# A change to a kernel

A Trainium2 kernel in raw Bass. Each change is traced through the code before it is run; then its result is given, and at the end why.

## The inputs

From the reference program:

~~~python
D_MODEL = 1024
BATCH = 1
SEQ = 1024
DEPTH = 1
DEC_BATCH = 8
DEC_SEQ = 8
PAST_LEN = 1024
PAGE_SIZE = 128
MIX_W = D_MODEL
ATTN_W = MIX_W // 2
POOL_W = MIX_W - ATTN_W
HEAD_DIM = 64
N_HEADS = ATTN_W // HEAD_DIM
N_KV_HEADS = 2
HEADS_PER_KV = N_HEADS // N_KV_HEADS
SCALE = HEAD_DIM ** -0.5
ROT_DIM = HEAD_DIM // 4
ROPE_THETA = 500000.0
CMP_LEN = 32
CMP_STRIDE = 16
CMP_HID = HEAD_DIM
SEL_BLOCK = 64
SEL_TOPN = 16
WINDOW = 512
Q_BLOCK = 128
FORCE_BONUS = 1000.0
POOL_WINDOWS = (2, 4, 8, 16)
N_POOL_GROUPS = len(POOL_WINDOWS)
POOL_CH = POOL_W // N_POOL_GROUPS
POOL_HIST = max(POOL_WINDOWS) - 1
N_MEM = 256
MEM_HEADS = 4
MEM_HEAD_DIM = 128
MEM_W = MEM_HEADS * MEM_HEAD_DIM
D_FF = 4 * D_MODEL
EPS = 1e-6
KV_W = 2 * N_KV_HEADS * HEAD_DIM
IN_SPLITS = (ATTN_W, ATTN_W + KV_W, ATTN_W + 2 * KV_W, ATTN_W + 3 * KV_W, ATTN_W + 3 * KV_W + 3 * N_HEADS)
N_IN = ATTN_W + 3 * KV_W + 3 * N_HEADS + POOL_W
kernel_name = 'nsa_pool_hybrid_decode_step'
~~~

The reference program's inputs, by name, type and shape:

~~~text
x_prompt: float32 [1, 1024, 1024]
x_sample: float32 [8, 8, 1024]
cache_cmp_kv: float32 [1, 80, 128, 2, 2, 64]
cache_sel_kv: float32 [1, 80, 128, 2, 2, 64]
cache_win_kv: float32 [1, 8, 512, 2, 2, 64]
state_pool: float32 [1, 8, 15, 512]
cache_mem_kv: float32 [1, 8, 256, 2, 4, 128]
page_table: int32 [8, 8]
mem_prompt: float32 [1, 256, 1024]
w_in: float32 [1, 1024, 1816]
pe_cmp: float32 [1, 2, 32, 64]
w_cmp1: float32 [1, 2, 2048, 64]
w_cmp2: float32 [1, 2, 64, 64]
w_pool: float32 [1, 4, 128, 128]
g_attn_out: float32 [1, 512]
pool_scale: float32 [1, 512]
w_out: float32 [1, 1024, 1024]
g_norm1: float32 [1, 1024]
g_norm2: float32 [1, 1024]
g_mem: float32 [1, 1024]
w_mq: float32 [1, 1024, 512]
w_mkv: float32 [1, 1024, 1024]
w_mo: float32 [1, 512, 1024]
g_norm3: float32 [1, 1024]
w_up: float32 [1, 1024, 4096]
w_down: float32 [1, 4096, 1024]
g_final: float32 [1024]
~~~

## The kernel

This version passes the check below. Parts that the changes do not touch are left out, as marked.

~~~python
from contextlib import ExitStack
import numpy as np
import concourse.bass as bass
from concourse import mybir
F32 = mybir.dt.float32
F32R = mybir.dt.float32r
I32 = mybir.dt.int32
ALU = mybir.AluOpType
ACT = mybir.ActivationFunctionType
AX = mybir.AxisListType
P = 128
DM = 1024
SEQ = 1024
DB, DT = 8, 8
PAST = 1024
PAGE = 128
# ... lines 17 to 26 left out
NCMP = NCH - 1
# ... lines 28 to 31 left out
HIST = 15
EPS = 1e-6
NT = SEQ // P + 1
# ... lines 35 to 37 left out
def rows_of(i):
    return P if i < NT - 1 else DB * DT
# ... lines 40 to 47 left out
    def sem(self, name):
        s = self.nc.alloc_semaphore(f"{self.tag}_{name}")
        self.sems.append(s)
        return s
# ... lines 52 to 57 left out
        self.eng, self.sem, self.n = eng, sem, 0
# ... lines 59 to 62 left out
def project(nc, tag, tiles, x_of, gain, weight, width, y, store, s_st, t, ident, rope=None, table=None, wait_stores=True, ahead=None):
    n_grp = -(-width // 512)
    step = -(-width // n_grp // 4) * 4
    groups = [(a, min(a + step, width)) for a in range(0, width, step)]
    RAW = 4
    with ExitStack() as ctx:
        ph = Phase(nc, ctx, tag)
# ... lines 70 to 73 left out
        junk = ph.sb("junk", [P, DM])
# ... lines 75 to 77 left out
        stat = ph.sb("stat", [P, 4, NT])
        acc = [[ph.ps(f"acc{b}{g}", [P, 512]) for g in range(len(groups))] for b in range(2)]
# ... lines 80 to 92 left out
        s_sum = ph.sem("squares_summed")
        s_ms = ph.sem("mean_square_made")
        s_sd = ph.sem("root_taken")
# ... lines 96 to 108 left out
        with nc.Block() as block:
# ... lines 110 to 144 left out
            def _(act):
                act.dma_start(gT[:, :], gain.rearrange("(c p) -> p c", p=P),
                              allow_slow_non_contiguous=True).then_inc(s_g, 16)
                def square_sum(j):
# ... lines 149 to 155 left out
                    nc.scalar.activation(junk[0:r, :], x_t[0:r, j % 2, :], ACT.Square,
                                         accum_out=stat[0:r, 0, j:j + 1]).then_inc(s_sum, 1)
# ... lines 158 to 185 left out
            def _(dve):
# ... lines 187 to 196 left out
                def rotate(chain, j, i, r):
                    q = y[0:r, i, C_Q:C_Q + AW].rearrange("p (h d) -> p h d", d=HD)
                    k = y[0:r, i, C_KS:C_KS + 2 * KVW].rearrange("p (b u g d) -> p b u g d", b=2, u=2, g=NG)[:, :, 0]
                    for part in range(2):
# ... lines 201 to 218 left out
                        last = nc.vector.tensor_tensor(o2, tt[2], tt[3], ALU.add)
# ... lines 220 to 241 left out
                for j, i in enumerate(tiles):
# ... lines 243 to 247 left out
                    for g, (a, b) in enumerate(groups):
                        if g % 2 == 0:
                            dve.wait_ge(s_mm, ng * j + g + 1)
                            nc.vector.tensor_copy(y[0:r, i, a:b], acc[j % 2][g][0:r, 0:b - a]).then_inc(s_yv, 1)
# ... lines 252 to 257 left out
            def _(pe):
# ... lines 259 to 271 left out
                for j, i in enumerate(tiles):
# ... lines 273 to 280 left out
                    if j:
                        order = [(g, c) for g in range(ng) for c in range(KC)]
                    else:
                        order = [(g, c) for c in range(KC) for g in range(ng)]
# ... lines 285 to 294 left out
def pool_branch(nc, t, ident, x_of, mT, y_new, w_raw, s_w, s_pool, p_pool, s_st):
# ... lines 296 to 300 left out
    with ExitStack() as ctx:
        ph = Phase(nc, ctx, "pool")
# ... lines 303 to 307 left out
        junk = ph.sb("junk", [P, DM])
        gT = ph.sb("gT", [P, KC])
        stat = ph.sb("stat", [P, 4, NT])
# ... lines 311 to 315 left out
        acc = [ph.ps(f"acc{k}", [P, 512]) for k in range(4)]
# ... lines 317 to 323 left out
        s_sum = ph.sem("squares_summed")
        s_ms = ph.sem("mean_square_made")
        s_sd = ph.sem("root_taken")
# ... lines 327 to 348 left out
        groups = [3, 2, 1, 0]
# ... lines 350 to 352 left out
        with nc.Block() as block:
            @block.sync
            def _(sp):
# ... lines 356 to 361 left out
                sp.dma_start(s_pool[:, 0:HIST - DT, :], t["state_pool"][0, :, DT:HIST, :]).then_inc(s_st, 16)
# ... lines 363 to 366 left out
                sp.dma_start(p_pool, y_new[0:HIST, :]).then_inc(s_st, 16)
                for b in range(DB):
                    sp.dma_start(s_pool[b, HIST - DT:HIST, :], y_new[HIST + b * DT:HIST + b * DT + DT, :]
                                 ).then_inc(s_st, 16)
# ... lines 371 to 381 left out
            def _(pe):
# ... lines 383 to 406 left out
                def mix(g):
                    pe.wait_ge(s_d, groups.index(g) + 1)
# ... lines 409 to 449 left out
            def _(act):
                act.dma_start(gT[:, :], t["g_norm1"][0].rearrange("(c p) -> p c", p=P),
                              allow_slow_non_contiguous=True).then_inc(s_g, 16)
                def square_sum(i):
# ... lines 454 to 458 left out
                    if i:
                        act.wait_ge(s_sum, i)
                    nc.scalar.activation(junk[0:r, :], x_t[0:r, i % XS, :], ACT.Square,
                                         accum_out=stat[0:r, 0, i:i + 1]).then_inc(s_sum, 1)
                    act.wait_ge(s_ms, i + 1)
                    nc.scalar.activation(stat[0:r, 2, i:i + 1], stat[0:r, 1, i:i + 1], ACT.Sqrt).then_inc(s_sd, 1)
# ... lines 465 to 538 left out
            def _(dve):
                chain = Chain(dve, s_dve)
                def scale_x(i):
                    r = rows_of(i)
                    dve.wait_ge(s_sum, i + 1)
                    nc.vector.tensor_scalar(stat[0:r, 1, i:i + 1], stat[0:r, 0, i:i + 1], 1.0 / DM, EPS,
                                            ALU.mult, ALU.add).then_inc(s_ms, 1)
                    dve.wait_ge(s_sd, i + 1)
# ... lines 547 to 549 left out
                def lo(i):
                    r = rows_of(i)
                    for h in range(2):
                        dve.wait_ge(s_th, 2 * i + h + 1)
                        at = (slice(None), slice(4 * h, 4 * h + 4), slice(i * P, i * P + r))
# ... lines 555 to 562 left out
                def averages(g):
                    dve.wait_ge(s_ext, unit_no(g, 2))
                    wide = 2 << g
                    cur, m, at = ext[:, g, :], 1, 1
                    while m < wide:
# ... lines 568 to 570 left out
                        cur, m, at = new, 2 * m, at + 1
# ... lines 572 to 574 left out
                    tail = cur[:, p_len:length].rearrange("p (b s) -> p b s", b=DB)[:, :, HIST:seq_len]
# ... lines 576 to 578 left out
                    dve.wait_ge(s_d, groups.index(g) + 1)
# ... lines 580 to 613 left out
class CompressInputs:
    def __init__(self, nc, ctx, t, table):
        ph = Phase(nc, ctx, "cmpin")
# ... lines 617 to 626 left out
    def load_pages(self, eng, q, pages, loaded):
        cache = self.t["cache_cmp_kv"][0].rearrange("n (p r) u g d -> n p (r u g d)", r=2)
        half = PAGE // 2
# ... lines 630 to 646 left out
def compress(nc, t, ident, ahead, o, ck_s, cv_s, ck_hi, ck_lo, cv_p, s_stored, n_stored):
# ... lines 648 to 654 left out
    with ExitStack() as ctx:
        ph = Phase(nc, ctx, "cmp")
# ... lines 657 to 692 left out
        with nc.Block() as block:
# ... lines 694 to 837 left out
            def _(dve):
                chain = Chain(dve, s_dve)
                nc.vector.memset(z[:, :, :, :, :, NCMP:NCH], 0.0)
                def lo(q):
                    v = q // 2
                    n = P // n_j
                    for k in range(4):
# ... lines 845 to 848 left out
                        at = (slice(None), v % 2, slice(None), slice(None), q % 2, slice(k * n, (k + 1) * n))
                        nc.vector.tensor_tensor(rT_lo[at], psT[u % 3][:, :, :].rearrange("p c (m j) -> p c j m", j=n_j),
                                                rT_hi[at].bitcast(F32), ALU.subtract).then_inc(s_rl, 1)
# ... lines 852 to 907 left out
S_COLS = S_CMP0 + NCH
N_MID = PAST // SELB - 2
def sample_attention(nc, t, ident, table, o, yq, q_rot, ck_s, cv_s, aT):
    R = NH * DT
    KV = 4
    with ExitStack() as ctx:
        ph = Phase(nc, ctx, "smp")
# ... lines 915 to 926 left out
        stat = ph.sb("stat", [R, 2, 16])
# ... lines 928 to 982 left out
        with nc.Block() as block:
# ... lines 984 to 1018 left out
            def _(pe):
# ... lines 1020 to 1038 left out
                def scores(b):
# ... lines 1040 to 1043 left out
                    while c < S_COLS:
                        end = min(S_COLS, (c // 512 + 1) * 512, *[x for x in (S_WIN0, S_CMP0) if x > c] or [S_COLS])
# ... lines 1046 to 1096 left out
            def _(act):
# ... lines 1098 to 1101 left out
                def copy_keys(b):
                    for k, members in enumerate(key_sets):
                        act.wait_ge(s_kt, 4 * b + k + 1)
                        c0 = members[0][0]
# ... lines 1106 to 1116 left out
                def cmp_exp(b):
                    st = stat[:, b % 2]
                    act.wait_ge(s_mc, b + 1)
                    nc.scalar.activation(sc[:, b % 2, S_CMP0:S_COLS], sc[:, b % 2, S_CMP0:S_COLS], ACT.Exp,
                                         bias=st[:, 3:4], scale=SCALE, accum_out=st[:, 4:5]).then_inc(s_ec, 1)
# ... lines 1122 to 1124 left out
                for b in range(DB):
                    st = stat[:, b % 2]
                    act.wait_ge(s_m, b + 1)
                    for v, (c0, c1) in enumerate(((0, N_SEL), (S_WIN0, S_CMP0))):
                        nc.scalar.activation(sc[:, b % 2, c0:c1], sc[:, b % 2, c0:c1], ACT.Exp, bias=st[:, 8 + v:9 + v],
                                             scale=SCALE, accum_out=st[:, 10 + v:11 + v]).then_inc(s_e, 1)
# ... lines 1131 to 1149 left out
            def _(dve):
# ... lines 1151 to 1154 left out
                nc.vector.reciprocal(gate_tok[:, :], gate_tok[:, :]).then_inc(s_gt, 1)
# ... lines 1156 to 1163 left out
                def cmp_max(b):
# ... lines 1165 to 1169 left out
                    nc.vector.tensor_tensor(S, flat[:, 0:S_COLS], mask[:, :], ALU.add).then_inc(s_sm, 1)
# ... lines 1171 to 1231 left out
def prompt_attention(nc, t, ident, yq, q_rot, ck_hi, ck_lo, cv_p, aT):
    LAG = 2
    n_tiles = NT - 1
    order = list(range(1, n_tiles)) + [0]
# ... lines 1236 to 1244 left out
    def steps():
# ... lines 1246 to 1248 left out
        for u in range(len(units) + 1):
# ... lines 1250 to 1257 left out
            for hh in range(HPG):
# ... lines 1259 to 1262 left out
                for k in range(4):
# ... lines 1264 to 1270 left out
                    if hh == 0 and k == 0 and u >= 2:
                        yield "drain", (u - 2, 0)
# ... lines 1273 to 1282 left out
        yield "drain", (len(units) - 1, 0)
    def cols_of(i):
        return (i + 1) * P, (min(i, WB - 1) + 1) * P
    with ExitStack() as ctx:
        ph = Phase(nc, ctx, "att")
# ... lines 1288 to 1299 left out
        stat = ph.sb("stat", [P, 2 * HPG, 16])
# ... lines 1301 to 1330 left out
        s_f = ph.sem("factors_made")
# ... lines 1332 to 1346 left out
        for kind, arg in steps():
# ... lines 1348 to 1350 left out
        with nc.Block() as block:
# ... lines 1352 to 1355 left out
            def _(pool):
# ... lines 1357 to 1363 left out
                def double_queries(i):
                    if i != order[0]:
                        pool.wait_ge(s_qt, prep_no((order[order.index(i) - 1], 4)) + 1)
# ... lines 1367 to 1374 left out
                for kind, arg in steps():
# ... lines 1376 to 1379 left out
                    if kind == "scale":
# ... lines 1381 to 1383 left out
                        pool.wait_ge(s_f, n + 1)
# ... lines 1385 to 1387 left out
                        c1 = P_WIN0 + cols_of(i)[1]
# ... lines 1389 to 1393 left out
            def _(pe):
                def product(u, arg):
                    i, g = units[u]
                    c0, branch, kb = key_blocks(u)[arg]
                    n = base[u] + arg
                    last = arg == len(key_blocks(u)) - 1
                    rows = NCMP if branch == 2 else P
# ... lines 1401 to 1413 left out
                for kind, arg in steps():
# ... lines 1415 to 1418 left out
                    if kind == "prep":
                        i, s = arg
                        pe.wait_ge(s_kd if s == 0 else s_qd, i + 1 if s == 0 else order.index(i) + 1)
# ... lines 1422 to 1464 left out
                    elif kind == "block":
                        u, b = arg
                        n = base[u] + b
                        c0, branch, _ = key_blocks(u)[b]
# ... lines 1469 to 1483 left out
            def _(act):
# ... lines 1485 to 1490 left out
                for kind, arg in steps():
# ... lines 1492 to 1503 left out
                    elif kind == "sel exp":
# ... lines 1505 to 1510 left out
                        nc.scalar.activation(prob[:, slot, 0:nsel], flatA[:, a0:a0 + nsel], ACT.Exp, bias=stat[:, slot, 1:2],
                                             accum_out=stat[:, slot, 5:6]).then_inc(s_ea, 1)
                    elif kind == "win exp":
# ... lines 1514 to 1521 left out
                        nc.scalar.activation(prob[:, slot, P_CMP0:P_COLS], flatB[:, b1:b1 + NCH], ACT.Exp,
                                             bias=stat[:, slot, 0:1], accum_out=stat[:, slot, 4:5]).then_inc(s_eb, 1)
# ... lines 1524 to 1529 left out
                    elif kind == "drain":
# ... lines 1531 to 1538 left out
            def _(dve):
# ... lines 1540 to 1543 left out
                nc.vector.reciprocal(flat_gate, flat_gate).then_inc(s_g, 1)
                dve.wait_ge(s_g, 1)
                for kind, arg in steps():
# ... lines 1547 to 1584 left out
                    elif kind == "scale":
# ... lines 1586 to 1593 left out
                        nc.vector.tensor_tensor(st[:, 12:15], st[:, 8:11], gate[:, i, HPG * g + hh, :], ALU.mult
                                                ).then_inc(s_f, 1)
                        dve.wait_ge(s_f, n + 1)
# ... lines 1597 to 1606 left out
                    elif kind == "drain":
# ... lines 1608 to 1613 left out
                        nc.vector.tensor_tensor(dst[HD:P], halves[HD:P, 1], other[HD:P], ALU.add).then_inc(s_od, 1)
def mix_out(nc, t, x_of, aT, mT, x, raw, s_w, s_next, s_pool_stored):
    with ExitStack() as ctx:
        ph = Phase(nc, ctx, "out")
# ... lines 1618 to 1625 left out
        stat = ph.sb("stat", [P, NT, 6])
        acc = [[ph.ps(f"acc{k}{h}", [P, 512]) for h in range(2)] for k in range(2)]
# ... lines 1628 to 1635 left out
        s_ms = ph.sem("mean_squares_made")
        s_sd = ph.sem("roots_taken")
# ... lines 1638 to 1641 left out
        s_y = ph.sem("half_added")
# ... lines 1643 to 1645 left out
        with nc.Block() as block:
# ... lines 1647 to 1667 left out
            def _(pe):
                pe.wait_ge(s_one, 1)
                def sums(j):
                    r = rows_of(j)
                    pe.wait_ge(s_sq, j + 1)
                    if j >= 2:
                        pe.wait_ge(s_ms, j - 1)
# ... lines 1675 to 1680 left out
                for j in range(NT):
                    r = rows_of(j)
                    pe.wait_ge(s_ml, j + 1)
                    if j:
                        order = [(h, c) for h in range(2) for c in range(KC)]
                    else:
                        order = [(h, c) for c in range(KC) for h in range(2)]
                    for h, c in order:
                        if j and c == 0:
                            pe.wait_ge(s_y, 2 * (j - 1) + h + 1)
# ... lines 1691 to 1700 left out
            def _(act):
                def squares(j):
# ... lines 1703 to 1706 left out
                    nc.scalar.activation(sq[:, j % 2, 4:8, 0:r], mT[:, :, cols(j)], ACT.Square).then_inc(s_sq, 1)
# ... lines 1708 to 1718 left out
                for j in range(NT):
# ... lines 1720 to 1723 left out
                    act.wait_ge(s_ms, j + 1)
                    nc.scalar.activation(stat[0:r, j, 2:4], stat[0:r, j, 0:2], ACT.Sqrt).then_inc(s_sd, 1)
            @block.vector
            def _(dve):
# ... lines 1728 to 1749 left out
                for j in range(NT):
# ... lines 1751 to 1755 left out
                    nc.vector.tensor_scalar(stat[0:r, j, 0:2], psN[j % 2][0:r, :], 1.0 / AW, EPS, ALU.mult,
                                            ALU.add).then_inc(s_ms, 1)
                    dve.wait_ge(s_sd, j + 1)
                    chain(nc.vector.reciprocal(stat[0:r, j, 4:6], stat[0:r, j, 2:4]))
                    for h in range(2):
                        xh = x[0:r, j, 512 * h:512 * h + 512]
# ... lines 1762 to 1764 left out
                        nc.vector.scalar_tensor_tensor(xh, acc[1][h][0:r, :], stat[0:r, j, 5:6], xh, ALU.mult,
                                                       ALU.add).then_inc(s_y, 1)
# ... lines 1767 to 1769 left out
        self.g_3 = shared[:, 0:DM]
        self.junk = shared[:, DM:2 * DM]
        self.xs = shared[:, 4 * DM:6 * DM].rearrange("p (k n) -> p k n", k=2)
        self.stat = stat
        self.s_g = nc.alloc_semaphore("mlp_gain_loaded")
def cross_attention(nc, t, ident, o, x, raw, s_raw, mlp_loads, shared, mlp_in):
# ... lines 1776 to 1783 left out
    with ExitStack() as ctx:
        ph = Phase(nc, ctx, "cross")
# ... lines 1786 to 1790 left out
        xs = ph.sb("xs", [P, DM])
        xT_hi = ph.sb("xT_hi", [P, KC, P], F32R)
        xT_lo = ph.sb("xT_lo", [P, KC, P], F32R)
        stat = ph.sb("stat", [P, NT, 4])
# ... lines 1795 to 1826 left out
        s_sum = ph.sem("squares_summed")
        s_ms = ph.sem("mean_square_made")
        s_sd = ph.sem("root_taken")
# ... lines 1830 to 1847 left out
        s_y = ph.sem("products_made")
# ... lines 1849 to 1868 left out
        with nc.Block() as block:
            @block.sync
            def _(sp):
# ... lines 1872 to 1883 left out
                sp.dma_start(mlp_in.g_3, t["g_norm3"].broadcast_to([P, DM])).then_inc(mlp_in.s_g, 16)
# ... lines 1885 to 1888 left out
            def _(pe):
                def x_transposes(p):
# ... lines 1891 to 1896 left out
                    for c in range(KC):
                        m = nc.tensor.transpose(psT[c // 4][:, c % 4, 0:r], xs[0:r, c * P:(c + 1) * P], ident[0:r, 0:r])
                        if c % 4 == 3:
                            m.then_inc(s_tr, 1)
                def q_products(p):
# ... lines 1902 to 1905 left out
                    for c in range(KC):
                        if p == 0:
                            pe.wait_ge(s_lo, c + 1)
                        for n_pass, (a, b) in enumerate(((xT_hi, wq_hi), (xT_hi, wq_lo), (xT_lo, wq_hi))):
# ... lines 1910 to 1918 left out
                def scores(j):
# ... lines 1920 to 1922 left out
                    for h in range(MH):
                        for n_pass, (a, b) in enumerate(((qT_hi, kT_hi), (qT_hi, kT_lo), (qT_lo, kT_hi))):
# ... lines 1925 to 1944 left out
                def back(j, half):
                    r = rows_of(j)
                    pe.wait_ge(s_ol, j + 1)
                    if j + half:
                        pe.wait_ge(s_x, 2 * j + half)
                    if j == 0:
                        pe.wait_ge(s_lo, len(weights))
                    for h in range(MH):
                        for n_pass, (a, b) in enumerate(((oT_hi, wo_hi), (oT_hi, wo_lo), (oT_lo, wo_hi))):
                            m = nc.tensor.matmul(psY[0:r, :], a[:, h, 0:r], b[:, h, 512 * half:512 * half + 512],
                                                 start=(h == 0 and n_pass == 0), stop=(h == MH - 1 and n_pass == 2))
                    m.then_inc(s_y, 1)
# ... lines 1957 to 2018 left out
                for half in range(2):
                    back(i_s, half)
            @block.scalar
            def _(act):
                def norm(p):
# ... lines 2024 to 2027 left out
                    nc.scalar.activation(xs[0:r, :], x[0:r, i, :], ACT.Square,
                                         accum_out=stat[0:r, i, 0:1]).then_inc(s_sum, 1)
                    act.wait_ge(s_ms, p + 1)
                    nc.scalar.activation(stat[0:r, i, 2:3], stat[0:r, i, 1:2], ACT.Sqrt).then_inc(s_sd, 1)
# ... lines 2032 to 2057 left out
                def o_hi(j, r, src):
                    if j:
                        act.wait_ge(s_y, 2 * j)
# ... lines 2061 to 2077 left out
                for j in range(n_prompt):
                    act.wait_ge(s_m, j + 1)
                    for h in range(MH):
                        nc.scalar.activation(prob[:, h, :], psS[:, h, :], ACT.Exp, bias=sm[:, j % 2, 1, h:h + 1],
                                             scale=scale, accum_out=sm[:, j % 2, 2, h:h + 1]).then_inc(s_e, 1)
# ... lines 2083 to 2100 left out
                    nc.scalar.activation(prob_s[:, :], psH[0:R, 0:NMEM], ACT.Exp, bias=sm_s[:, j % 2, 1:2],
                                         scale=scale, accum_out=sm_s[:, j % 2, 2:3]).then_inc(s_se, 1)
                    if j + 3 < NT:
                        x_hi(j + 3)
                def first_squares(i):
# ... lines 2106 to 2108 left out
                    nc.scalar.activation(mlp_in.junk, x[:, i, :], ACT.Square,
                                         accum_out=mlp_in.stat[:, 0, i, 0:1]).then_inc(s_fs, 1)
# ... lines 2111 to 2119 left out
                nc.scalar.activation(mlp_in.stat[:, 0, 0:mlp_in.FIRST, 2], mlp_in.stat[:, 0, 0:mlp_in.FIRST, 1], ACT.Sqrt
                                     ).then_inc(s_fr, 1)
            @block.vector
            def _(dve):
                chain = Chain(dve, s_dve)
                def norm(p):
                    i = tiles[p]
                    r = rows_of(i)
                    dve.wait_ge(s_sum, p + 1)
                    nc.vector.tensor_scalar(stat[0:r, i, 1:2], stat[0:r, i, 0:1], 1.0 / DM, EPS, ALU.mult,
                                            ALU.add).then_inc(s_ms, 1)
                    dve.wait_ge(s_sd, p + 1)
                    chain(nc.vector.reciprocal(stat[0:r, i, 3:4], stat[0:r, i, 2:3]))
                    nc.vector.tensor_scalar(xs[0:r, :], x[0:r, i, :], stat[0:r, i, 3:4], None, ALU.mult).then_inc(s_xn, 1)
# ... lines 2134 to 2143 left out
                def add_y(j, half):
                    r = rows_of(j)
                    dve.wait_ge(s_y, 2 * j + half + 1)
                    xh = x[0:r, j, 512 * half:512 * half + 512]
                    nc.vector.tensor_tensor(xh, psY[0:r, :], xh, ALU.add).then_inc(s_x, 1)
# ... lines 2149 to 2164 left out
                def sample_scale(b):
                    st = sm_s[:, b % 2]
                    dve.wait_ge(s_se, b + 1)
                    chain(nc.vector.reciprocal(st[:, 3:4], st[:, 2:3]))
# ... lines 2169 to 2191 left out
                for j in range(n_prompt):
# ... lines 2193 to 2199 left out
                    chain(nc.vector.reciprocal(sm[:, j % 2, 3, :], sm[:, j % 2, 2, :]))
# ... lines 2201 to 2217 left out
                nc.vector.tensor_scalar(first[:, :, 1], first[:, :, 0], 1.0 / DM, EPS, ALU.mult, ALU.add).then_inc(s_fm, 1)
                o_lo(i_s, r_s, out_s)
                dve.wait_ge(s_fr, 1)
                chain(nc.vector.reciprocal(first[:, :, 3], first[:, :, 2]))
                dve.wait_ge(mlp_in.s_g, 16)
                dve.wait_ge(s_o, n_prompt)
                for i in range(2):
                    nc.vector.scalar_tensor_tensor(mlp_in.xs[:, i, :], x[:, i, :], first[:, i, 3:4], mlp_in.g_3, ALU.mult, ALU.mult)
                add_y(i_s, 0)
                add_y(i_s, 1)
PF = 2
def mlp_raw(raw):
    flat = raw[:, :, :].rearrange("p c n -> p (c n)")
    half = 2 * KC * PF * P
    return (flat[:, 0:half].rearrange("p (k c n) -> p k c n", k=2, c=KC),
            flat[:, half:2 * half].rearrange("p (k a n) -> p k a n", k=2, a=PF))
def mlp_load(eng, t, up_raw, dn_raw, s_r, f, k):
    at = bass.DynSlice(f * P + PF * P * k, PF * P)
    eng.dma_start(up_raw[:, k], t["w_up"][0].rearrange("(c p) n -> p c n", p=P)[:, :, at]).then_inc(s_r[k], 16)
# ... lines 2237 to 2242 stand in the diff
        g_3, xs, junk, stat = mlp_in.g_3, mlp_in.xs, mlp_in.junk, mlp_in.stat
        g_last = ph.sb("g_last", [P, DM])
        xT_hi = ph.sb("xT_hi", [P, 2, KC, 3 * P], F32R)
        xT_lo = ph.sb("xT_lo", [P, 2, KC, 3 * P], F32R)
        up_hi = ph.sb("up_hi", [P, 2, KC, P], F32R)
        up_lo = ph.sb("up_lo", [P, 2, KC, P], F32R)
        dn_hi = ph.sb("dn_hi", [P, 2, DM], F32R)
        dn_lo = ph.sb("dn_lo", [P, 2, DM], F32R)
# ... lines 2251 to 2254 left out
        low_rows = ph.sb("low_rows", [DB * DT, 2, 512])
        acc = [[ph.ps(f"acc{k}{h}", [P, 512]) for h in range(2)] for k in range(3)]
        psU = [ph.ps(f"psU{k}", [P, 512]) for k in range(2)]
        s_gl = ph.sem("final_gain_loaded")
# ... lines 2259 to 2262 left out
        s_sum = ph.sem("squares_summed")
        s_ms = ph.sem("mean_square_made")
        s_sd = ph.sem("root_taken")
# ... lines 2266 to 2271 left out
        s_h2 = ph.sem("relu_squared")
        s_hh = ph.sem("hidden_hi_made")
        s_hl = ph.sem("hidden_lo_made")
        s_dn = ph.sem("hidden_block_used")
# ... lines 2276 to 2284 stand in the diff
                if i + 1 in groups[g]:
                    yield "norm", i + 1
                for h in range(2):
                    yield "x", (g, i, h)
        def steps():
            n = 0
            for kind, arg in tile_steps(0):
                yield kind, arg, n
                n += kind == "x"
            for g in range(len(groups)):
                todo = [("final", i) for i in groups[g - 1]] if g else []
                todo += list(tile_steps(g + 1)) if g + 1 < len(groups) else []
                last = g == len(groups) - 1
                f0, f1 = (4, n_f - 4) if last else (16, n_f)
                f = 0
                while f < n_f:
                    if f == f0:
                        yield "loop", (g, g * n_f + f0, g * n_f + f1), n
                        f, n = f1, n + f1 - f0
                        continue
                    yield "f", (g, g * n_f + f - f % 4, f % 4), n
                    f, n = f + 1, n + 1
                    if f >= 2 and todo:
# ... lines 2308 to 2316 stand in the diff
        for kind, arg, n in plan:
            if kind == "x":
                n_x += 1
                drained[n] = (s_tl, n_x)
            elif kind == "f":
                n_up += 1
                drained[n] = (s_re, n_up)
            elif kind == "loop":
# ... lines 2325 to 2329 left out
        def is_last(i, u):
            return isinstance(i, int) and i + u == n_f * len(groups) - 1
        with nc.Block() as block:
            @block.sync
            def _(sp):
# ... lines 2335 to 2339 left out
                for g in range(len(groups)):
                    for k in range(2):
                        if g:
                            load(g, 0, k)
# ... lines 2344 to 2358 stand in the diff
                    w = width(g)
                    pe.wait_ge(s_ul, i + (u + 1))
                    for c in range(KC):
                        for n_pass, (a, b) in enumerate(((up_hi, xT_hi), (up_hi, xT_lo), (up_lo, xT_hi))):
                            m = nc.tensor.matmul(psU[n % 2][:, 0:w], a[:, u % 2, c, :], b[:, g % 2, c, 0:w],
                                                 start=(c == 0 and n_pass == 0), stop=(c == KC - 1 and n_pass == 2))
                    m.then_inc(s_up, 1)
                def down(g, i, u, first=False, end=False):
                    pe.wait_ge(s_hl, i + (u + 1))
# ... lines 2368 to 2378 stand in the diff
                                                            start=(first and n_pass == 0), stop=(end and n_pass == 1))
                                continue
                            for n_pass, (a, b) in enumerate(((h_hi, dn_hi), (h_hi, dn_lo), (h_lo, dn_hi))):
                                last = nc.tensor.matmul(acc[k][half][0:r, :], a[:, u % 2, at:at + r],
# ... lines 2383 to 2396 stand in the diff
                            m = nc.tensor.transpose(psU[n % 2][:, c * P:c * P + r],
                                                    xs[0:r, i % 2, (4 * h + c) * P:(4 * h + c + 1) * P], ident[0:r, 0:r])
                        m.then_inc(s_tr, 1)
                        n_t += 1
                    elif kind == "f":
# ... lines 2402 to 2407 left out
                    elif kind == "loop":
                        g, m0, m1 = arg
                        with pe.Fori(m0, m1, 4) as i:
                            for u in range(4):
# ... lines 2412 to 2430 stand in the diff
                    if reached(i, u, 2):
                        act.wait_ge(s_up, i + (u - 1))
                    nc.scalar.copy(up_hi[:, u % 2], up_raw[:, k, :, a * P:(a + 1) * P]).then_inc(s_uh, 1)
                def down_part(i, u):
                    k, a = u % 4 // PF, u % PF
                    if reached(i, u, 2):
                        act.wait_ge(s_dn, i + (u - 1))
                    nc.scalar.copy(dn_hi[:, u % 2], dn_raw[:, k, a, :]).then_inc(s_dh, 1)
                def hidden(g, i, u, n):
# ... lines 2440 to 2451 left out
                    if reached(i, u, 2):
                        act.wait_ge(s_dn, i + (u - 1))
                    nc.scalar.activation(h_hi[:, u % 2, 0:w], h_r[:, 0:w], ACT.Square).then_inc(s_hh, 1)
                    if not is_last(i, u):
                        down_part(i, u + 1)
                for kind, arg, n in plan:
                    if kind == "norm":
                        if arg >= mlp_in.FIRST:
                            norm(0, arg)
                            n_s += 1
                    elif kind == "x":
# ... lines 2463 to 2469 stand in the diff
                        nc.scalar.copy(xT_hi[:, g % 2, 4 * h:4 * h + 4, k * P:k * P + r], src).then_inc(s_th, 1)
                        n_t += 1
                    elif kind == "f":
                        hidden(*arg, n)
                    elif kind == "loop":
                        g, m0, m1 = arg
# ... lines 2476 to 2497 stand in the diff
                    chain(nc.vector.reciprocal(st[:, 3:4], st[:, 2:3]))
                    return st[:, 3:4]
                def up_part(i, u):
# ... lines 2501 to 2509 left out
                def hidden(g, i, u):
# ... lines 2511 to 2516 left out
                    dve.wait_ge(s_re, i + (u + 1))
                    if reached(i, u, 1):
                        dve.wait_ge(s_hl, i + u)
# ... lines 2520 to 2526 stand in the diff
                    nc.vector.tensor_tensor(h_lo[:, u % 2, 0:w], h_2[:, 0:w], h_hi[:, u % 2, 0:w].bitcast(F32),
                                            ALU.subtract).then_inc(s_hl, 1)
                    if not is_last(i, u):
                        down_part(i, u + 1)
                for kind, arg, n in plan:
                    if kind == "norm":
# ... lines 2533 to 2549 stand in the diff
                        sl = (slice(None), g % 2, slice(4 * h, 4 * h + 4), slice(k * P, k * P + r))
                        nc.vector.tensor_tensor(xT_lo[sl], src, xT_hi[sl].bitcast(F32), ALU.subtract).then_inc(s_tl, 1)
                        n_t += 1
                    elif kind == "f":
                        hidden(*arg)
                    elif kind == "loop":
                        g, m0, m1 = arg
                        with dve.Fori(m0, m1, 4) as i:
                            for u in range(4):
                                hidden(g, i, u)
# ... lines 2560 to 2581 stand in the diff
            "w_out", "g_norm1", "g_norm2", "g_mem", "w_mq", "w_mkv", "w_mo", "g_norm3", "w_up", "w_down", "g_final"]
OUTS = [("y_prompt", (1, SEQ, DM)), ("y_sample", (DB, DT, DM)),
        ("p_cmp_kv", (1, 1, SEQ, 2, NG, HD)), ("p_sel_kv", (1, 1, SEQ, 2, NG, HD)),
        ("p_win_kv", (1, 1, WIN, 2, NG, HD)), ("p_pool", (1, 1, HIST, PW)), ("p_mem_kv", (1, 1, NMEM, 2, MH, MD)),
# ... lines 2586 to 2616 left out
def build(nc, t, o):
    with ExitStack() as ctx:
# ... lines 2619 to 2624 left out
        all_tiles = [0, NT - 1] + list(range(1, NT - 1))
# ... lines 2626 to 2645 left out
        with ExitStack() as c2:
            def store_kv(eng, sem, i):
# ... lines 2648 to 2653 left out
                for name, c in (("cmp", C_KC), ("sel", C_KS), ("win", C_KW)):
                    if i < NT - 1:
                        dst = o[f"p_{name}_kv"][0, 0].rearrange("n u g d -> n (u g d)")
                        at = i * P - (SEQ - dst.shape[0])
                        if at < 0:
                            continue
                        eng.dma_start(dst[at:at + P, :], yq[:, i, c:c + KVW]).then_inc(sem, 16)
                        n += 1
                    elif name != "win":
# ... lines 2663 to 2691 left out
        w_out_raw = top.sb("w_out_raw", [P, KC, DM])
# ... lines 2693 to 2697 left out
        x = top.sb("x", [P, NT, DM])
# ... lines 2699 to 2701 left out
        shared = top.sb("shared", [P, 6 * DM])
# ... lines 2703 to 2722 left out
~~~

## The check

Each version is built for the chip and then run in the instruction-level simulator with its race detector on. The run must end, and the outputs must be finite and agree with the reference within bounds. A version can fail by a data race, a semaphore race, a deadlock, NaN or inf, wrong values, a read of memory that it has not written, or a refusal by the build. The simulator fills memory that was never written with NaN and refuses most reads of bytes that still belong to an earlier tile.

## Change 1, to the kernel above

~~~diff
--- before.py
+++ after.py
@@ -2237,6 +2237,10 @@
     eng.dma_start(dn_raw[:, k], t["w_down"][0][at, :].rearrange("(a p) n -> p a n", p=P)).then_inc(s_r[k], 16)
 def mlp(nc, t, ident, x, y_of, s_st, up_raw, dn_raw, s_r, mlp_in):
     groups = [(0, 1, 2), (3, 4, 5), (6, 7, 8)]
+    order = [0, 1, 2, 3, 4, NT - 1] + list(range(5, NT - 1))
+    SAMPLE = order.index(NT - 1)
+    LAST = len(groups) - 1
+    assert SAMPLE not in groups[LAST]
     n_f = DFF // P
     with ExitStack() as ctx:
         ph = Phase(nc, ctx, "mlp")
@@ -2276,9 +2280,14 @@
         s_acc = ph.sem("half_added")
         s_lr = ph.sem("low_rows_moved")
         s_y = ph.sem("y_ready")
+        s_tile = ph.sem("last_group_tile_multiplied")
+        s_f = ph.sem("last_factor_made")
+        s_yp = ph.sem("y_scaled_by_pool")
         s_dve = ph.sem("vector_chain")
+        def rows(i):
+            return rows_of(order[i])
         def width(g):
-            return sum(rows_of(i) for i in groups[g])
+            return sum(rows(i) for i in groups[g])
         def tile_steps(g):
             yield "norm", groups[g][0]
             for i in groups[g]:
@@ -2308,9 +2317,7 @@
                         kind, arg = todo.pop(0)
                         yield kind, arg, n
                         n += kind == "x"
-                yield "end", (g, 0), n
-            for i in groups[-1]:
-                yield "final", i, n
+                yield "end" if g < LAST else "tail", (g, 0), n
         plan = list(steps())
         drained = {}
         n_x = n_up = 0
@@ -2344,15 +2351,29 @@
                     with sp.Fori(4, n_f - 3, 4) as f:
                         for k in range(2):
                             load(g, f, k)
+                for k, i in enumerate(groups[LAST][:-1]):
+                    sp.wait_ge(s_yp, k + 1)
+                    sp.dma_start(y_of(order[i]), x[:, order[i], :]).then_inc(s_st, 16)
+                y_last, x_last = y_of(order[NT - 1]), x[:, order[NT - 1], :]
+                sp.wait_ge(s_y, len(groups[0]) * LAST + 1)
+                sp.dma_start(y_last[:, 0:512], x_last[:, 0:512]).then_inc(s_st, 16)
+                sp.wait_ge(s_yp, len(groups[LAST]))
+                sp.dma_start(y_last[:, 512:DM], x_last[:, 512:DM]).then_inc(s_st, 16)
+                sp.wait_ge(s_st, 16 * (NT + 1))
             @block.gpsimd
             def _(pool):
                 pool.wait_ge(s_up, 1)
                 pool.dma_start(g_last[:, :], t["g_final"].rearrange("(a n) -> a n", a=1).broadcast_to([P, DM])
                                ).then_inc(s_gl, 16)
-                for i in range(NT):
+                for i in range(groups[LAST][0]):
                     pool.wait_ge(s_y, i + 1)
-                    pool.dma_start(y_of(i), x[0:rows_of(i), i, :]).then_inc(s_st, 16)
-                pool.wait_ge(s_st, 16 * NT)
+                    pool.dma_start(y_of(order[i]), x[0:rows(i), order[i], :]).then_inc(s_st, 16)
+                pool.wait_ge(s_gl, 16)
+                for k, i in enumerate(groups[LAST]):
+                    at = slice(0, DM) if i < NT - 1 else slice(512, DM)
+                    pool.wait_ge(s_f, k + 1)
+                    nc.gpsimd.scalar_tensor_tensor(x[:, order[i], at], x[:, order[i], at], stat[:, 1, order[i], 3:4],
+                                                   g_last[:, at], ALU.mult, ALU.mult).then_inc(s_yp, 1)
             @block.tensor
             def _(pe):
                 def up(g, i, u, n):
@@ -2368,11 +2389,11 @@
                     pe.wait_ge(s_dl, i + (u + 1))
                     at = 0
                     for k, tile in enumerate(groups[g]):
-                        r = rows_of(tile)
+                        r = rows(tile)
                         for half in range(2):
                             if first and g:
                                 pe.wait_ge(s_acc, 6 * (g - 1) + 2 * k + half + 1)
-                            if tile == NT - 1:
+                            if tile == SAMPLE:
                                 for n_pass, b in enumerate((dn_hi, dn_lo)):
                                     last = nc.tensor.matmul(acc[k][half][:, :], h_hi[:, u % 2, at:at + 2 * r],
                                                             b[:, u % 2, 512 * half:512 * half + 512],
@@ -2383,14 +2404,17 @@
                                                         b[:, u % 2, 512 * half:512 * half + 512],
                                                         start=(first and n_pass == 0), stop=(end and n_pass == 2))
                         at += r
-                    last.then_inc(s_dn, 1)
+                        if g == LAST and end:
+                            last.then_inc(s_tile, 1)
+                    if g < LAST or not end:
+                        last.then_inc(s_dn, 1)
                 n_t = 0
                 for kind, arg, n in plan:
                     if kind in ("x", "f") and n >= 2:
                         pe.wait_ge(*drained[n - 2])
                     if kind == "x":
                         g, i, h = arg
-                        r = rows_of(i)
+                        r = rows(i)
                         if i >= 2:
                             pe.wait_ge(s_xn, i - 1)
                         for c in range(4):
@@ -2412,19 +2436,19 @@
                                 pe.wait_ge(s_re, i + (u - 1))
                                 up(g, i, u, n + u)
                                 down(g, i, u - 1)
-                    elif kind == "end":
+                    elif kind in ("end", "tail"):
                         down(arg[0], n_f * arg[0], n_f - 1, end=True)
             @block.scalar
             def _(act):
                 n_s = n_t = 0
                 def norm(which, i):
-                    r = rows_of(i)
+                    r = rows(i)
                     if n_s:
                         act.wait_ge(s_sum, n_s)
-                    nc.scalar.activation(junk[0:r, :], x[0:r, i, :], ACT.Square,
-                                         accum_out=stat[0:r, which, i, 0:1]).then_inc(s_sum, 1)
+                    nc.scalar.activation(junk[0:r, :], x[0:r, order[i], :], ACT.Square,
+                                         accum_out=stat[0:r, which, order[i], 0:1]).then_inc(s_sum, 1)
                     act.wait_ge(s_ms, n_s + 1)
-                    nc.scalar.activation(stat[0:r, which, i, 2:3], stat[0:r, which, i, 1:2], ACT.Sqrt).then_inc(s_sd, 1)
+                    nc.scalar.activation(stat[0:r, which, order[i], 2:3], stat[0:r, which, order[i], 1:2], ACT.Sqrt).then_inc(s_sd, 1)
                 def up_part(i, u):
                     k, a = u % 4 // PF, u % PF
                     act.wait_ge(s_r[k], i * 8 + 32 * (u // 4 + 1))
@@ -2463,7 +2487,7 @@
                         g, i, h = arg
                         act.wait_ge(s_tr, n_t + 1)
                         k = i - groups[g][0]
-                        r = rows_of(i)
+                        r = rows(i)
                         if g >= 2:
                             act.wait_ge(s_up, n_f * (g - 1))
                         src = psU[n % 2][:, :].rearrange("p (c t) -> p c t", c=4)[:, :, 0:r]
@@ -2476,22 +2500,38 @@
                         with act.Fori(m0, m1, 4) as i:
                             for u in range(4):
                                 hidden(g, i, u, n + u)
-                    elif kind == "end" and NT - 1 in groups[arg[0]]:
+                    elif kind == "end" and SAMPLE in groups[arg[0]]:
                         act.wait_ge(s_dn, n_f * (arg[0] + 1))
                         r = DB * DT
                         for half in range(2):
-                            nc.scalar.copy(low_rows[:, half, :], acc[NT - 1 - groups[arg[0]][0]][half][r:2 * r, :]).then_inc(s_lr, 1)
+                            nc.scalar.copy(low_rows[:, half, :], acc[SAMPLE - groups[arg[0]][0]][half][r:2 * r, :]).then_inc(s_lr, 1)
                     elif kind == "final":
                         act.wait_ge(s_acc, 2 * (arg + 1))
                         norm(1, arg)
                         n_s += 1
+                    elif kind == "tail":
+                        def last_square(i):
+                            act.wait_ge(s_acc, 2 * (i + 1))
+                            act.wait_ge(s_sum, n_s + i - groups[LAST][0])
+                            nc.scalar.activation(junk[:, :], x[:, order[i], :], ACT.Square,
+                                                 accum_out=stat[:, 1, order[i], 0:1]).then_inc(s_sum, 1)
+                        def last_root(i):
+                            act.wait_ge(s_ms, n_s + i - groups[LAST][0] + 1)
+                            nc.scalar.activation(stat[:, 1, order[i], 2:3], stat[:, 1, order[i], 1:2], ACT.Sqrt).then_inc(s_sd, 1)
+                        a, b, c = groups[LAST]
+                        last_square(a)
+                        last_root(a)
+                        last_square(b)
+                        last_root(b)
+                        last_square(c)
+                        last_root(c)
             @block.vector
             def _(dve):
                 chain = Chain(dve, s_dve)
                 n_s = n_t = 0
                 def rms(which, i):
-                    r = rows_of(i)
-                    st = stat[0:r, which, i]
+                    r = rows(i)
+                    st = stat[0:r, which, order[i]]
                     dve.wait_ge(s_sum, n_s + 1)
                     nc.vector.tensor_scalar(st[:, 1:2], st[:, 0:1], 1.0 / DM, EPS, ALU.mult, ALU.add).then_inc(s_ms, 1)
                     dve.wait_ge(s_sd, n_s + 1)
@@ -2520,7 +2560,7 @@
                     nc.vector.tensor_tensor(h_2[:, 0:w], h_r[:, 0:w], h_r[:, 0:w], ALU.mult).then_inc(s_h2, 1)
                     dve.wait_ge(s_h2, i + (u + 1))
                     dve.wait_ge(s_hh, i + (u + 1))
-                    if NT - 1 in groups[g]:
+                    if SAMPLE in groups[g]:
                         w -= DB * DT
                         nc.vector.tensor_tensor(h_hi[:, u % 2, w + DB * DT:w + 2 * DB * DT], h_2[:, w:w + DB * DT],
                                                 h_hi[:, u % 2, w:w + DB * DT].bitcast(F32), ALU.subtract)
@@ -2533,17 +2573,17 @@
                         i = arg
                         if i < 2:
                             continue
-                        r = rows_of(i)
-                        f = stat[:, 0, i, 3:4]
+                        r = rows(i)
+                        f = stat[:, 0, order[i], 3:4]
                         if i >= mlp_in.FIRST:
                             f = rms(0, i)
                             n_s += 1
                         dve.wait_ge(s_tr, 2 * (i - 1))
-                        nc.vector.scalar_tensor_tensor(xs[0:r, i % 2, :], x[0:r, i, :], f, g_3[0:r, :], ALU.mult,
+                        nc.vector.scalar_tensor_tensor(xs[0:r, i % 2, :], x[0:r, order[i], :], f, g_3[0:r, :], ALU.mult,
                                                        ALU.mult).then_inc(s_xn, 1)
                     elif kind == "x":
                         g, i, h = arg
-                        r = rows_of(i)
+                        r = rows(i)
                         dve.wait_ge(s_th, n_t + 1)
                         src = psU[n % 2][:, :].rearrange("p (c t) -> p c t", c=4)[:, :, 0:r]
                         k = i - groups[g][0]
@@ -2560,22 +2600,50 @@
                     elif kind == "end":
                         g = arg[0]
                         for k, i in enumerate(groups[g]):
-                            r = rows_of(i)
+                            r = rows(i)
                             for half in range(2):
                                 if k == 0 and half == 0:
                                     dve.wait_ge(s_dn, n_f * (g + 1))
-                                xh = x[0:r, i, 512 * half:512 * half + 512]
-                                if i == NT - 1:
+                                xh = x[0:r, order[i], 512 * half:512 * half + 512]
+                                if i == SAMPLE:
                                     dve.wait_ge(s_lr, half + 1)
                                     chain(nc.vector.tensor_tensor(xh, low_rows[:, half, :], xh, ALU.add))
                                 nc.vector.tensor_tensor(xh, acc[k][half][0:r, :], xh, ALU.add).then_inc(s_acc, 1)
+                    elif kind == "tail":
+                        def last_add(k):
+                            i = groups[LAST][k]
+                            dve.wait_ge(s_tile, k + 1)
+                            for half in range(2):
+                                xh = x[:, order[i], 512 * half:512 * half + 512]
+                                nc.vector.tensor_tensor(xh, acc[k][half][:, :], xh, ALU.add).then_inc(s_acc, 1)
+                        def last_mean(k):
+                            st = stat[:, 1, order[groups[LAST][k]]]
+                            dve.wait_ge(s_sum, n_s + k + 1)
+                            nc.vector.tensor_scalar(st[:, 1:2], st[:, 0:1], 1.0 / DM, EPS, ALU.mult, ALU.add).then_inc(s_ms, 1)
+                        def last_factor(k):
+                            st = stat[:, 1, order[groups[LAST][k]]]
+                            dve.wait_ge(s_sd, n_s + k + 1)
+                            nc.vector.reciprocal(st[:, 3:4], st[:, 2:3]).then_inc(s_f, 1)
+                        last_add(0)
+                        last_add(1)
+                        last_mean(0)
+                        last_factor(0)
+                        last_add(2)
+                        last_mean(1)
+                        last_factor(1)
+                        last_mean(2)
+                        last_factor(2)
+                        dve.wait_ge(s_f, 3)
+                        i = order[groups[LAST][2]]
+                        nc.vector.scalar_tensor_tensor(x[:, i, 0:512], x[:, i, 0:512], stat[:, 1, i, 3:4], g_last[:, 0:512],
+                                                       ALU.mult, ALU.mult).then_inc(s_y, 1)
                     else:
                         i = arg
-                        r = rows_of(i)
+                        r = rows(i)
                         dve.wait_ge(s_gl, 16)
                         f = rms(1, i)
                         n_s += 1
-                        nc.vector.scalar_tensor_tensor(x[0:r, i, :], x[0:r, i, :], f, g_last[0:r, :], ALU.mult,
+                        nc.vector.scalar_tensor_tensor(x[0:r, order[i], :], x[0:r, order[i], :], f, g_last[0:r, :], ALU.mult,
                                                        ALU.mult).then_inc(s_y, 1)
 IN_NAMES = ["x_prompt", "x_sample", "cache_cmp_kv", "cache_sel_kv", "cache_win_kv", "state_pool", "cache_mem_kv",
             "page_table", "mem_prompt", "w_in", "pe_cmp", "w_cmp1", "w_cmp2", "w_pool", "g_attn_out", "pool_scale",
~~~

### Trace

1. Hunks in diff order.
 - Setup: `order = [0,1,2,3,4,8,5,6,7]`, `SAMPLE = 5`, `LAST = 2`; groups now hold positions.
 - Semaphores `s_tile`, `s_f`, `s_yp`; `rows`, `width` by position (384, 320, 384).
 - `steps`: the last group ends in "tail"; its finals are gone.
 - SP: four stores from `x`, final wait on `s_st`.
 - Pool: six stores, then three `scalar_tensor_tensor` on `x`, `stat`, `g_last`.
 - PE: sample test by position; `s_tile` per tile of the last `down`, which drops its `s_dn`.
 - ACT: `order[i]` indices, low-row copy in group 1, tail of squares and roots.
 - DVE: same indices, sample split in group 1, tail of adds, means, factors and one half-tile scaling.

2. Does every tile appear once under a consistent index? Positions 0..8 map to tiles 0,1,2,3,4,8,5,6,7. `x` and `stat` are indexed by `order[i]`; `xs`, `s_xn`, `s_tr`, `s_acc` and `s_y` by position. The prefilled `mlp_in.xs` holds tiles 0 and 1, which are positions 0 and 1. The prefilled `stat[:, 0, 0:FIRST]` agrees with positions while FIRST is at most 5, since `order` is the identity there. The value of FIRST is in left-out lines; nothing printed contradicts that bound.

3. Group 1 with the sample. Position 5 is its third tile, k = 2, so `at = 256`, r = 64. PE reads `h_hi[:, u % 2, 256:384]`. DVE has w = 320, then `w -= 64` gives 256, and it writes the residual to columns 320:384; ACT wrote 0:320. All 128 columns are therefore written before `s_hl`, which PE waits for. `h_lo` is written to 256, and the two ordinary tiles read 0:256. Transposes fill `xT_hi` columns 256:320, and `width(1)` is 320, so `up` reads no unwritten column.

4. The move out of group 1 is new: can ACT overwrite `h_hi` columns 320:384 for group 2 before the residual was used? ACT's write is behind `act.wait_ge(s_dn, i + (u - 1))`, counting PE's finished use of that slot. PE's use was behind `s_hl`, incremented by a DVE instruction after the residual. Closed in that direction. On entry from group 0, DVE's residual write follows `s_hh`, whose ACT instruction already waited for the same `s_dn`. Closed as well.

5. End of group 1. PE's `down(1, 32, 31, end=True)` still increments `s_dn`, because g < LAST, making it 64. ACT waits `n_f * 2 = 64`, then copies rows 64:128 of `acc[5 - 3]`, that is `acc[2]`. DVE waits 64, adds k = 0 and 1, then waits `s_lr` 1 and 2, adds low rows through `chain`, adds the bank and increments `s_acc`.
 May PE's group 2 start overwrite `acc[2]` while ACT reads? It waits `s_acc >= 6 + 4 + half + 1`, which only DVE's add after `s_lr` supplies. ACT reading half 1 while DVE reads half 0 uses separate banks. No collision; the 8 banks are 6 plus 2 as before.
 ACT sits in this wait before the group 2 steps, but PE's end needs only `s_hl` and `s_dl` up to 64, produced by earlier hidden steps. No cycle there.

6. The removed `s_dn` increment. The total becomes 95. The largest printed wait within the hidden steps is at index 95: `i + (u - 1)` = 94. The "end" waits are 32 and 64. DVE's tail waits `s_tile` instead. Closed for the printed waits.

7. PE tail: `down(2, 64, 31, end=True)` waits `s_hl` and `s_dl` at 96. For k = 0, 1, 2 the last matmul of half 1 increments `s_tile`. The Trainium skill (TensorE) states that matmuls complete in program order, so `s_tile >= k + 1` covers both halves of that tile. DVE then reads `acc[k]` while PE writes `acc[k+1]`, in other banks, which the PSUM rules allow.

8. Tail order, ACT against DVE. `s_acc` is 12 after groups 0 and 1.
 - DVE add 0 and add 1: 14, 16. ACT square a waits 14, gives `s_sum = n_s + 1`.
 - DVE mean 0 waits that, gives `s_ms = n_s + 1`; ACT root a follows; DVE factor 0 waits `s_sd`, gives `s_f = 1`.
 - DVE add 2: 18. ACT square b waits 16 and `s_sum n_s + 1`, so `junk` is free. Mean 1, root b, factor 1: `s_f = 2`.
 - Square c waits 18; mean 2, root c, factor 2: `s_f = 3`.
 No wait precedes its own producer. `n_s` advances once per norm on both engines: ACT for positions from FIRST and per final, DVE likewise. Each read of `stat` follows a semaphore from its writer, the DVE's own last read included through `dve.wait_ge(s_f, 3)`.

9. Pool scaling. `i` runs 6, 7, 8 and `i < NT - 1` makes the last one columns 512:1024 of tile 7; DVE takes 0:512. These are disjoint bytes. Does Pool's in-place write race with ACT's square or DVE's add? `s_f` k+1 comes from the reciprocal, behind `s_sd`, behind the root, behind `s_ms`, behind `s_sum`, with the square itself behind `s_acc`. Both are ordered before it. `g_last` is covered by `pool.wait_ge(s_gl, 16)`; DVE waited for it in its finals.
 Operands are fp32 in SBUF, all starting at partition 0, no PSUM, so the GpSimd PSUM prohibition is met. The skill does not say whether GpSimd takes `scalar_tensor_tensor` with a pointer scalar; a residual risk of refusal. The Q7 cores are not ordered with each other, but no Pool instruction reads what a previous Pool compute instruction wrote.

10. Stores. Pool: positions 0..5, behind `s_y` 1..6 from the six finals, which all still occur: finals of group 0 in g = 1, of group 1 in g = 2. The spacing of pops keeps the same two lists of three. SP: `s_yp` 1, 2 store tiles 5, 6; `s_y >= 3 * 2 + 1 = 7` is met by DVE's half-tile scaling; `s_yp >= 3` covers the other half. Total increments 6 + 2 + 2 = 10, and SP waits `16 * (NT + 1) = 160`. Only the full total is waited on, so no partial mixture of the two queues' increments can satisfy it. Is the base zero? The earlier wait of `16 * NT` for nine stores is consistent with a zero base. Pool needs no wait of its own because SP drains all ten.

11. SP's waits come after all weight loads in its program, so they hold up no load. In the plan, PE handles "tail" in its tuple test, ACT and DVE in their own branches before DVE's `else`; `drained` ignores it. Names `a, b, c` in ACT's body shadow nothing read by its helpers, which assign their own `k, a`. `tile == SAMPLE` on PE and `i == SAMPLE` on DVE use positions consistently.

12. Forecast: no printed line gives a race, cycle, short count or mis-indexed tile. The riskiest new access is Pool's in-place write of `x` beside ACT and DVE, closed by `pool.wait_ge(s_f, k + 1)` and the chain behind it. What remains is the legality of the GpSimd instruction, and FIRST. A pass is expected.

Verdict before the run: it passes the check (chance of passing: 82 in 100).

### Result

The version was refused by the build.

~~~text
ValueError: I-14245: Engine Pool is invalid for TensorScalarPtr instruction. Must be DVE. A scalar_tensor_tensor runs only on the Vector engine (DVE), and the compiler refuses the program. Use nc.vector.scalar_tensor_tensor
  line 2788, in kernel: build(nc, t, o)
  line 2778, in build: mlp(nc, t, ident, x, lambda i: y_p[i] if i < NT - 1 else y_s, stored[3], up_raw, dn_raw, s_mlp_w, mlp_in)
  line 2363, in mlp: @block.gpsimd
  line 2375, in _: nc.gpsimd.scalar_tensor_tensor(x[:, order[i], at], x[:, order[i], at], stat[:, 1, order[i], 3:4],
~~~

## Trying a fix

Step 9 names a refusal of this instruction as a residual risk, but leaves it open. The message settles it: `nc.gpsimd.scalar_tensor_tensor`, which change 1 adds in `mlp`'s `@block.gpsimd`, lowers to TensorScalarPtr, and Pool is invalid for it. It is the only printed call of that form on Pool; the others are on `nc.vector`. A repair can keep the last group's scaling on Pool without the fused form. Two `tensor_tensor` products do so: `x` times the factor, read with a step of 0 along the row, then times `g_last`. This avoids a pointer scalar, which the opcode's name makes doubtful on Pool. The second product reads what the first wrote, so a semaphore must stand between them. Only the second may increment `s_yp`, which keeps SP's counts.

~~~diff
--- before.py
+++ after.py
@@ -2284,4 +2284,5 @@
         s_f = ph.sem("last_factor_made")
         s_yp = ph.sem("y_scaled_by_pool")
+        s_yf = ph.sem("y_times_factor")
         s_dve = ph.sem("vector_chain")
         def rows(i):
@@ -2373,6 +2374,9 @@
                     at = slice(0, DM) if i < NT - 1 else slice(512, DM)
                     pool.wait_ge(s_f, k + 1)
-                    nc.gpsimd.scalar_tensor_tensor(x[:, order[i], at], x[:, order[i], at], stat[:, 1, order[i], 3:4],
-                                                   g_last[:, at], ALU.mult, ALU.mult).then_inc(s_yp, 1)
+                    xi = x[:, order[i], at]
+                    factor = stat[:, 1, order[i], 3:4].broadcast_to([P, at.stop - at.start])
+                    nc.gpsimd.tensor_tensor(xi, xi, factor, ALU.mult).then_inc(s_yf, 1)
+                    pool.wait_ge(s_yf, k + 1)
+                    nc.gpsimd.tensor_tensor(xi, xi, g_last[:, at], ALU.mult).then_inc(s_yp, 1)
             @block.tensor
             def _(pe):
~~~

Both products are plain `tensor_tensor` on fp32 SBUF operands from partition 0. The widths are 1024, 1024 and 512, and the order of multiplication stays (x · factor) · gain. `s_yf` reaches k + 1 before the second product of tile k, and `s_yp` still ends at 3. The new risks are `broadcast_to` on an SBUF slice, one more semaphore, and a fault further on that the refusal hid. None is visible in the printed lines, so a pass is likely. Chance of passing: 77 in 100.

The patched version stopped with an error in the simulator.

~~~text
RuntimeError: Attempt to update semaphore #103 mlp_outputs_stored but it's being used by a software dma
~~~

### A second try, on top of the first

The first fault is gone: the build accepted both products, and another fault that it hid now shows. The simulator refuses an update of `mlp_outputs_stored`, because a software DMA uses it. That semaphore is likely the `s_st` of `mlp`, passed as `stored[3]`. Before change 1 all nine stores were issued on Pool, hence by software descriptors. Change 1 keeps six there and gives four to SP, whose DMAs are hardware ones, all with `.then_inc(s_st, 16)`. Step 10 adds them to 160 and misses that the two kinds may not share a semaphore. SP's stores need one of their own: four increments of 16 make 64, and Pool's six leave `s_st` at 96. SP keeps both final waits. Moving all stores to SP would instead put its weight loads behind the early finals.

~~~diff
--- before.py
+++ after.py
@@ -2285,4 +2285,5 @@
         s_yp = ph.sem("y_scaled_by_pool")
         s_yf = ph.sem("y_times_factor")
+        s_sl = ph.sem("last_group_stored")
         s_dve = ph.sem("vector_chain")
         def rows(i):
@@ -2355,11 +2356,12 @@
                 for k, i in enumerate(groups[LAST][:-1]):
                     sp.wait_ge(s_yp, k + 1)
-                    sp.dma_start(y_of(order[i]), x[:, order[i], :]).then_inc(s_st, 16)
+                    sp.dma_start(y_of(order[i]), x[:, order[i], :]).then_inc(s_sl, 16)
                 y_last, x_last = y_of(order[NT - 1]), x[:, order[NT - 1], :]
                 sp.wait_ge(s_y, len(groups[0]) * LAST + 1)
-                sp.dma_start(y_last[:, 0:512], x_last[:, 0:512]).then_inc(s_st, 16)
+                sp.dma_start(y_last[:, 0:512], x_last[:, 0:512]).then_inc(s_sl, 16)
                 sp.wait_ge(s_yp, len(groups[LAST]))
-                sp.dma_start(y_last[:, 512:DM], x_last[:, 512:DM]).then_inc(s_st, 16)
-                sp.wait_ge(s_st, 16 * (NT + 1))
+                sp.dma_start(y_last[:, 512:DM], x_last[:, 512:DM]).then_inc(s_sl, 16)
+                sp.wait_ge(s_sl, 16 * (len(groups[LAST]) + 1))
+                sp.wait_ge(s_st, 16 * groups[LAST][0])
             @block.gpsimd
             def _(pool):
~~~

Each semaphore now serves one kind of DMA. SP waits for `s_sl` at 64, from its four stores, and for `s_st` at 96, from Pool's six, so all ten stores have landed before the block ends. The main new risk is a left-out wait on `stored[3]` for more than 96, which would never end. The old wait inside `mlp` already drained the stores, so such a wait is unlikely. A data race in the tail could still show. Chance of passing: 82 in 100.

The patched version passed the check.

The run confirms both parts, products and semaphores, as one patch. The products were also run without the second part, in the first try, where the build took them; the semaphore part was not run alone, and the patched version was not run on a chip. It cures both refusals and gives up the fused product and the shared count. "may not share a semaphore" says too much: the message objects to an update during use. "would instead put its weight loads behind the early finals" is false of stores issued after the loads. The tie of the name to `s_st` rests on left-out lines; the pass, after only SP's increments moved to `s_sl`, bears it out.

## Why change 1 failed

Two rules decide the case. The first is what the build's message states; the second is read from the simulator's message together with the patch that passed. A fused product of a tensor with a per-partition scalar and a second tensor belongs to the Vector engine. A semaphore that software DMAs are using takes no update from a DMA of the other kind. Before the change the final scaling was on `nc.vector`, and `pool.wait_ge(s_st, 16 * NT)` counted stores that Pool alone issued.

On a chip. The build refuses this version, so no program exists and nothing reaches a chip.

The trace in hindsight. Step 9 reached the deciding line and left the engine's acceptance as a residual risk; step 12 forecast a pass with that open and called the in-place write of `x` the riskiest access. The operand checks, fp32 in SBUF at partition 0 and no PSUM, say nothing about which engine owns the instruction. The printed code gave a warning: before this change each printed `scalar_tensor_tensor` call is on `nc.vector`. That is a reason to lower confidence, not proof of refusal.

Step 10 weighed the two queues on `s_st` by their total alone. The total of 160 is right, but it does not settle whether SP may update the semaphore while Pool's DMAs use it. SP's first increment is behind `s_yp`, which follows Pool's issue of its stores. Step 12 names only the GpSimd instruction and FIRST as what remains; that is false, since the semaphore shared by the two kinds of DMA remained too.

The patched version passed with the rest of the change in place: the order of positions, the sample in group 1, and the tail of adds, means and factors.

To carry over. When a change moves a fused vector instruction such as `scalar_tensor_tensor` to GpSimd, settle that this engine accepts that instruction before tracing semaphores. Legal memory, dtype and partitions do not settle it. When it moves some DMAs to another issuing engine, check which kind of DMA updates each semaphore, not only the total.
